# A change to a kernel

A Trainium2 kernel in raw Bass. Each change is traced through the code before it is run; then its result is given, and at the end why.

## The inputs

From the reference program:

~~~python
D_MODEL = 1024
BATCH = 1
SEQ = 512
DEPTH = 1
HEAD_DIM = 64
ATT_SLOTS = 8
DIL_PATTERNS = ((128, 1), (512, 4), (2048, 16))
N_DIL = 3
ATT_SUBHEADS = ATT_SLOTS * N_DIL
ATT_BLOCK = 128
ATT_Q = ATT_SUBHEADS * HEAD_DIM
ATT_KV = ATT_SLOTS * HEAD_DIM
ALIBI_MAX_EXP = 8.0
CONV_CH = 512
CONV_K = 31
MLSTM_HEADS = 4
MLSTM_DH = 128
MLSTM_W = MLSTM_HEADS * MLSTM_DH
MLSTM_CONV_K = 4
MLSTM_CHUNK = 128
N_BRANCH = 3
N_GROUPS_MOE = 4
EXPERTS_PER_GROUP = 8
N_EXPERTS = N_GROUPS_MOE * EXPERTS_PER_GROUP
TOP_K = 2
D_EXPERT = 256
MOE_BLOCK = 128
PLE_DIM = 256
EPS = 1e-6
SPLITS = (ATT_Q, ATT_KV, ATT_KV, 2 * CONV_CH, MLSTM_W, MLSTM_W, MLSTM_W, MLSTM_W,
          MLSTM_HEADS, MLSTM_HEADS, N_BRANCH * D_MODEL)
D_IN = sum(SPLITS)
SPLIT_IDX = tuple(int(c) for c in np.cumsum(SPLITS)[:-1])
kernel_name = "hybrid_dilated_conv_mlstm_hmoe"
~~~

The reference program's inputs, by name, type and shape:

~~~text
x: float32 [1, 512, 1024]
p: float32 [1, 1, 512, 256]
g_mix: float32 [1, 1024]
w_in: float32 [1, 1024, 8712]
conv_w: float32 [1, 31, 512]
conv_b: float32 [1, 512]
conv_ln_g: float32 [1, 512]
conv_ln_b: float32 [1, 512]
mlstm_conv_w: float32 [1, 4, 1024]
mlstm_conv_b: float32 [1, 1024]
mlstm_i_bias: float32 [1, 4]
mlstm_f_bias: float32 [1, 4]
w_br_att: float32 [1, 512, 1024]
w_br_conv: float32 [1, 512, 1024]
w_br_mlstm: float32 [1, 512, 1024]
w_out: float32 [1, 1024, 1024]
g_ffn: float32 [1, 1024]
w_router_g: float32 [1, 1024, 4]
b_router_g: float32 [1, 4]
w_router_e: float32 [1, 1024, 32]
b_router_e: float32 [1, 32]
w_exp_gate: float32 [1, 32, 1024, 256]
w_exp_up: float32 [1, 32, 1024, 256]
w_exp_down: float32 [1, 32, 256, 1024]
g_ple: float32 [1, 1024]
w_ple_gate: float32 [1, 1024, 1024]
w_ple_proj: float32 [1, 256, 1024]
g_final: float32 [1024]
~~~

## The kernel

This version passes the check below. Parts that the changes do not touch are left out, as marked.

~~~python
from contextlib import ExitStack
import numpy as np
import concourse.bass as bass
from concourse import mybir
F32 = mybir.dt.float32
F32R = mybir.dt.float32r
I32 = mybir.dt.int32
ALU = mybir.AluOpType
ACT = mybir.ActivationFunctionType
AXX = mybir.AxisListType.X
P = 128
D = 1024
SEQ = 512
T = SEQ // P
KD = D // P
# ... lines 16 to 19 left out
ROUNDS = 4
CH = 512
CONV_K = 31
MCONV_K = 4
DH = 128
# ... lines 25 to 28 left out
EPS = 1e-6
BLK = 64
M_AT = (0, 4 * P, 7 * P, 9 * P)
CM_CREDIT = 4
FREE = 1
# ... lines 34 to 39 left out
RING = 7
# ... lines 41 to 43 left out
_C = {}
# ... lines 45 to 52 left out
G_MIX, G_FFN, G_PLE, CONV_W, CONV_B, LN_G, LN_B, MCONV, EPS_COL, IF_BIAS, NCHAN = (
    0, 8, 16, 24, 148, 152, 156, 160, 200, 201, 202)
def constants():
    c = np.zeros((P, NCONST), np.float32)
    def put(name, value):
        at, n = _C[name]
# ... lines 59 to 86 left out
def build(nc, x, consts, chan, g_mix, r_bias, g_final, w_cm, w_tm, w_if, w_gate, w_branch, w_out,
          w_router, w_expert, w_pg, w_pp, pT, out):
    normed = nc.dram_tensor("normed", [SEQ, D], F32, kind="Internal").ap()
    expert_rows = nc.dram_tensor("expert_rows", [2 * SEQ, D], F32, kind="Internal").ap()
    x2_rows = nc.dram_tensor("x2_rows", [SEQ, D], F32, kind="Internal").ap()
    bound_rows = nc.dram_tensor("bound_rows", [4 * SEQ], F32, kind="Internal").ap()
    with ExitStack() as ctx:
# ... lines 94 to 97 left out
        def sem(name):
            return ctx.enter_context(nc.semaphore(name))
        x_sb = sb("x_sb", [P, T, D])
# ... lines 101 to 105 left out
        arena = sb("arena", [P, 128 * 256])
        def parts_in(name, tensor, shape, skip=0):
            return nc.alloc_sbuf_tensor_at(name, shape, F32R, offset=offset_of[tensor] + 4 * skip)
        x_parts = parts_in("x_parts", "x_sb", [P, T * D])
        hT_parts = parts_in("hT_parts", "hT", [P, KD, SEQ])
        mT_parts = parts_in("mT_parts", "mT", [P, KD, SEQ])
# ... lines 112 to 115 left out
        small = sb("small", [P, 96])
        banks = [ctx.enter_context(nc.psum_tensor(f"bank{i}", [P, 512], F32)) for i in range(8)]
        PA, PB, S_1, S_4, S_16, TR, OUT, MM = banks
        def const(name, rows=P):
            at, n = _C[name]
            return cst[0:rows, at:at + n]
        ident, ones = const("ident"), const("ones")
        class Place:
            def __init__(self, kib, memory=arena):
                self.at = int(kib * 256)
                self.memory = memory
            def take(self, *shape):
                n = int(np.prod(shape))
                piece = self.memory[:, self.at:self.at + n]
                self.at += n
                assert self.at <= 128 * 256
                names = "abc"[:len(shape)]
                if len(shape) > 1:
                    piece = piece.rearrange(f"p ({' '.join(names)}) -> p {' '.join(names)}",
                                            **dict(zip(names, shape)))
                return piece
        pl = Place(0)
        bias = pl.take(2, 1280)
        bias_flat = arena[:, 0:2560]
# ... lines 140 to 152 left out
        pl = Place(76)
# ... lines 154 to 162 left out
        sgo = pl.take(T, P)
        assert pl.at + KD * P <= 128 * 256
        cm_high_b = parts_in("cm_high_b", "arena", [P, KD * P], -(-pl.at // 8) * 8)[:, :]
        rows = Place(20).take(5, SEQ)
        xn = Place(4).take(T, D)
        gmix_row = Place(33).take(D)
        if_sum, forget, forget_log = (Place(10 + 2 * i).take(SEQ) for i in range(3))
# ... lines 170 to 176 stand in the diff
        rst = pl.take(SEQ)
        lnr = pl.take(SEQ)
# ... lines 179 to 191 stand in the diff
        pg_w = [Place(0).take(4096), Place(24).take(4096)]
        pg_low = [parts_in("pg_low0", "arena", [P, 4096])[:, :], parts_in("pg_low1", "arena", [P, 4096], 24 * 256)[:, :]]
        pg_high = [parts_in("pg_high0", "yT", [P, 4096])[:, :], parts_in("pg_high1", "arena", [P, 4096], 40 * 256)[:, :]]
        work = cst[:, 5 * P:5 * P + 1792]
        xT = [work[:, b * 512:(b + 1) * 512].rearrange("p (k h s) -> p k h s", k=KD // 2, h=2) for b in range(2)]
        h_high, h_low = mT_parts, hT_parts
        wtm_high = x_parts[:, 0:3 * D].rearrange("p (k c) -> p k c", k=KD)
# ... lines 199 to 203 left out
        wtm_low = Place(16, low_parts).take(KD, 3 * P)
        wg_low = [Place(at, low_parts).take(3, KD * P) for at in (0, 18)]
        wb_low = [Place(at, low_parts).take(3, 4 * P) for at in (12, 30)]
        y_high = [Place(at, y_parts).take(ROUNDS, SEQ) for at in (14, 0, 22)]
        wb_high = [x_parts[:, 3 * D:3 * D + 512], x_parts[:, 3 * D + 512:4 * D], Place(30, y_parts).take(4 * P)]
        hx = [work[:, 1024 + b * P:1024 + (b + 1) * P].rearrange("p (j s) -> p j s", j=2) for b in range(2)]
        sgx = [work[:, 1280 + b * P:1280 + (b + 1) * P] for b in range(2)]
# ... lines 211 to 222 stand in the diff
        yr = [mflat[:, (ROWS + b) * 512:(ROWS + b + 1) * 512] for b in range(ROWS)]
        normed_halves = normed.rearrange("s (h c) -> (s h) c", h=2)
        expert_halves = expert_rows.rearrange("s (h c) -> (s h) c", h=2)
        GU, HT, Y, HIT, HIT_WEIGHT, OVER_HIT = (MM, S_1), S_4, (OUT, S_16), PA, S_16, PB
# ... lines 227 to 255 left out
        ss, rr, ss2, rr2, ss3, rr3, ss4, rr4 = (small[:, 4 * i:4 * i + 4] for i in range(8))
        mx3 = small[:, 32:38].rearrange("p (b g) -> p b g", b=2)
        nmx = small[:, 38:40]
        den = small[:, 40:48]
# ... lines 260 to 265 stand in the diff
        x_loaded = [sem(f"x_loaded{t}") for t in range(T)]
        chan_loaded = sem("chan_loaded")
# ... lines 268 to 273 left out
        rooted = sem("rooted")
# ... lines 275 to 286 left out
        x2_spilled = sem("x2_spilled")
# ... lines 288 to 292 left out
        rounded = sem("rounded")
# ... lines 294 to 297 left out
        gate_split = sem("gate_split")
# ... lines 299 to 342 left out
        branch_done = sem("branch_done")
        gate_read = sem("gate_read")
        branch_read = sem("branch_read")
        merge_step = sem("merge_step")
        merged = sem("merged")
        wo_loaded = sem("wo_loaded")
        x2_mm = sem("x2_mm")
        x2_ready = sem("x2_ready")
        x2_squared = sem("x2_squared")
        n2_ready = sem("n2_ready")
# ... lines 353 to 359 stand in the diff
        slots_ready = sem("slots_ready")
        table_ready = sem("table_ready")
# ... lines 362 to 364 left out
        we_loaded = [sem(f"we_loaded{b}") for b in range(RING)]
# ... lines 366 to 397 left out
        CONV_IN_UNIT = (15, 18, 21, 23, 25, 27, 29, 30, 31)
        CONV_LAST_ROUND = (15, 20, 25, 29, 31, 31, 31, 31, 31)
# ... lines 400 to 406 stand in the diff
        @block.sync
        def _(sp):
            sp.dma_start(chn[:, :], chan).then_inc(chan_loaded, 16)
            for t in range(T):
                sp.dma_start(x_sb[:, t, :], x[t * P:(t + 1) * P, :]).then_inc(x_loaded[t], 16)
# ... lines 412 to 414 left out
            def column_weights(r, n):
                sp.wait_ge(cm_done, r * CM_ORDER + n + 1)
# ... lines 417 to 448 left out
            sp.wait_ge(cm_done, CM_CREDIT + ROUNDS * CM_ORDER)
            gate_weights(0, 0)
            sp.wait_ge(tm_done, ROUNDS * T)
            branch_weights(0, 0)
            sp.wait_ge(y_ready, FREE + 2 * ROUNDS)
# ... lines 454 to 459 stand in the diff
            sp.dma_start(wo, w_out).then_inc(wo_loaded, 16)
            for dt in range(KD - 2):
                sp.wait_ge(branch_done, 3 * (dt + 1))
# ... lines 463 to 503 stand in the diff
                    sp.wait_ge(up_done, 1)
                    up_weights(n)
                if n + 1 < NEXP:
                    sp.wait_ge(up_done, n + 2 - RING)
                    up_weights(n + 1)
                if n >= EARLY:
                    sp.wait_ge(down_done, n + 1 - RING)
                    down_weights(n)
            def x2_row_back(t):
                sp.dma_start(x_sb[:, t, :], x2_rows[t * P:(t + 1) * P, :]).then_inc(rows_loaded[t], 16)
# ... lines 514 to 525 left out
            sp.dma_start(gfin_sb, g_final.partition_broadcast(P)).then_inc(params_loaded, 16)
            sp.wait_ge(routed, 1)
            n_over = sp.value_load(ctl[0:1, 0:1], min_val=0, max_val=MAX_OVER)
            with sp.If(n_over > 0):
                with sp.Fori(0, MAX_OVER) as j:
                    with sp.If(j < n_over):
                        sp.wait_ge(down_done, NEXP + j)
                        e = sp.value_load(ctl[0:1, bass.ds(j + 1, 1)], min_val=0, max_val=NEXP - 1)
                        sp.dma_start(up_w[3], w_expert[e, :, 0:4096]).then_inc(ov_w, 16)
                        sp.dma_start(down_w[3], w_expert[e, :, 4096:6144]).then_inc(ov_w, 16)
# ... lines 536 to 540 left out
            for t in range(T):
                for cols in (slice(0, D),) if t < T - 1 else (slice(0, 512), slice(512, D)):
                    sp.wait_ge(out_ready, t + 1 + (cols.start > 0))
                    sp.dma_start(out[t * P:(t + 1) * P, cols], x_sb[:, t, cols]).then_inc(stored, 16)
            sp.wait_ge(stored, (T + 1) * 16)
        @block.scalar
        def _(act):
            roots = [0]
            def root(dst, total, squared, count):
                roots[0] += 1
                act.wait_ge(squared, count)
                act.activation(dst, total, ACT.Sqrt, scale=1.0 / D, bias=chn[:, EPS_COL:EPS_COL + 1]).then_inc(rooted, 1)
# ... lines 553 to 596 left out
            def tile_out(r, n):
                act.wait_ge(cm_done, CM_CREDIT + r * CM_ORDER + n + 1)
                dst, scale = {0: (raw[:, 0, MCONV_K - 1:], 1.0), 1: (raw[:, 1, MCONV_K - 1:], 1.0),
# ... lines 600 to 640 left out
            def exponents(r, u):
# ... lines 642 to 644 left out
                act.activation(sc[:, u % 2, 0:n], sc[:, u % 2, 0:n], ACT.Exp, bias=nmx[:, u % 2:u % 2 + 1],
                               accum_out=den[:, u:u + 1]).then_inc(exps_done, 1)
            def memory_weights(r, j):
                at, width = M_AT[j], (T - j) * P
                act.wait_ge(mbd_ready, r + 1)
                act.activation(wm[:, at:at + P], mbd[:, j * P:(j + 1) * P], ACT.Exp,
                               bias=ucol[:, j, r:r + 1], scale=-1.0).then_inc(m_weights, 1)
                if j < T - 1:
                    act.activation(wm[:, at + P:at + width], mb[:, r, (j + 1) * P:], ACT.Exp,
                                   bias=ucol[:, j, r:r + 1], scale=-1.0).then_inc(m_weights, 1)
# ... lines 655 to 683 left out
            def last_units(r):
                token_out(r, 0)
                for u in range(8):
# ... lines 687 to 702 left out
                    if u == 5:
                        act.wait_ge(y_ready, FREE + 2 * r)
                        act.activation(y_high[0][:, 0:r, :], yT[:, 0, 0:r, :], ACT.Copy).then_inc(y_rounded, 1)
# ... lines 706 to 711 left out
                    if u == 4:
                        for c in range(ROUNDS):
                            act.wait_ge(ln_step, c + 1)
                            act.activation(lnt[:, c], yT[:, 2, c, :], ACT.Square).then_inc(ln_act, 1)
                probs_copy(r, 7)
                act.activation(y_high[1][:, 0:r, :], yT[:, 1, 0:r, :], ACT.Copy).then_inc(y_rounded, 1)
                def conv_gate(c):
                    act.wait_ge(ln_step, 6 + c)
                    act.activation(sgl[:, c], yT[:, 2, c, :], ACT.Sigmoid, scale=chn[:, LN_G + c:LN_G + c + 1],
                                   bias=chn[:, LN_B + c:LN_B + c + 1]).then_inc(ln_act, 1)
# ... lines 722 to 724 left out
                act.wait_ge(y_ready, FREE + 2 * r + 1)
                act.activation(y_high[0][:, r, :], yT[:, 0, r, :], ACT.Copy).then_inc(y_rounded, 1)
# ... lines 727 to 729 left out
                act.wait_ge(y_ready, FREE + 2 * r + 2)
                act.activation(y_high[1][:, r, :], yT[:, 1, r, :], ACT.Copy).then_inc(y_rounded, 1)
# ... lines 732 to 747 left out
            projections(ROUNDS - 1)
            last_units(ROUNDS - 1)
# ... lines 750 to 757 stand in the diff
                    if dt == 0 and br == 1:
                        for c in range(ROUNDS):
# ... lines 760 to 768 left out
                    if br and dt and dt < KD - 1:
                        round_branch(dt + 1, br - 1)
# ... lines 771 to 792 stand in the diff
            act.activation(per[:, 0, 0, :], per[:, 0, 1, :], ACT.Exp).then_inc(act_step, 1)
# ... lines 794 to 796 left out
            def hidden_copy(n, b2):
                act.wait_ge(h_turned, n + 1)
                act.activation(hx[b2], HT[:, 0:P].rearrange("p (j s) -> p j s", j=2), ACT.Copy).then_inc(hx_ready, 1)
            def scale_rows(n, b2, slot, scattered):
# ... lines 801 to 803 left out
                act.activation(yr[slot], Y[b2][:, :], ACT.Copy, scale=table_w(n)).then_inc(y_scaled, 1)
            act.wait_ge(table_ready, 2)
            def round_pg(k):
                b, part = k // 4, slice(k % 4 * D, (k % 4 + 1) * D)
                if k % 4 == 0:
                    act.wait_ge(pg_loaded[b], 16)
                act.activation(pg_high[b][:, part], pg_w[b][:, part], ACT.Copy,
                               scale=chn[:, G_PLE + k:G_PLE + k + 1]).then_inc(rounded, 1)
# ... lines 812 to 824 left out
            def ple_out(t):
                act.wait_ge(ple_mm, 2 * t + 1)
                act.activation(ple_rows[t][:, 0:512], PA[:, :], ACT.Copy).then_inc(ple_copied[0], 1)
# ... lines 828 to 878 left out
        def _(pe):
            def mm(out, lhsT, rhs, start=True, stop=True):
                return pe.matmul(out, lhsT, rhs, start=start, stop=stop)
# ... lines 882 to 977 left out
            def merge_gate(dt, br, first=0, end=KD):
                s = dt % 2
                pe.wait_ge(gate_split, 3 * dt + br + 1)
                if dt:
                    pe.wait_ge(gate_read, 3 * (dt - 1) + br + 1)
                for k in range(first, end):
                    part = slice(k * P, (k + 1) * P)
                    last = split_product((PA, PB, S_16)[br][:, :], gate_high[br][:, part], wg_low[s][:, br, part],
                                         h_high[:, k, :], h_low[:, k, :], k == 0, k == KD - 1)
                if end == KD:
                    last.then_inc(gate_done, 1)
            def merge_branch(dt, br):
                s = dt % 2
                if dt == 0:
                    pe.wait_ge(y_split, (3, 4, 4 + ROUNDS)[br])
                else:
                    pe.wait_ge(branch_read, 3 * (dt - 1) + br + 1)
                pe.wait_ge(branch_split, 3 * dt + br + 1)
                for k in range(4):
                    part = slice(k * P, (k + 1) * P)
                    last = split_product((S_1, S_4, OUT)[br][:, :], wb_high[br][:, part], wb_low[s][:, br, part],
                                         y_high[br][:, k, :], y_low[:, br, k, :], k == 0, k == 3)
                last.then_inc(branch_done, 1)
# ... lines 1001 to 1034 left out
            def memory_out(r):
                pe.wait_ge(negmax_ready, r * 8 + 8)
                pe.wait_ge(m_weighted, (r + 1) * T)
                for i in range(T):
                    bank, at = (S_1, S_4)[i // 2], (i % 2) * (DH + 1)
# ... lines 1040 to 1051 left out
            def attention_turn(r):
                pe.wait_ge(att_out, FREE + 2 * r + 2)
# ... lines 1054 to 1076 left out
            merge_gate(0, 2, 0, KD // 2)
            memory_turn(ROUNDS - 1)
            merge_gate(0, 2, KD // 2, KD)
# ... lines 1080 to 1097 stand in the diff
                for half in range(2):
                    if t:
                        pe.wait_ge(read, 2 * t + half - 1)
                    for k in range(4):
# ... lines 1102 to 1150 stand in the diff
            for q in range(T):
                last = mm(TR[:, (q + 1) * NEXP:(T + 1) * NEXP], ones,
                          tmp[:, q, :].unsqueeze(1).to_broadcast([P, T - q, NEXP]), False, q == T - 1)
            last.then_inc(routing_mm, 1)
            def by_slot(bank, at, slots, entries, a):
                for side in range(2):
                    last = mm(bank[side * BLK:(side + 1) * BLK, at], slots[:, a, :], entries, a == 0, a == 2 * T - 1)
# ... lines 1158 to 1191 left out
            def down(n, b2, w, y_free):
                pe.wait_ge(hx_ready, n + 1)
                y_free()
                for j in range(2):
                    for side in range(2):
                        at = j * 1024 + side * 512
# ... lines 1198 to 1201 left out
            turn_block(0, 0, rows_gathered[0], 16, first=True)
            def expert_down(n):
                if n == RING:
# ... lines 1205 to 1211 stand in the diff
                    slot = (n + 1) % ROWS
                    turn_block(n + 1, slot, rows_gathered[slot], ((n + 1) // ROWS + 1) * 16)
# ... lines 1214 to 1233 left out
            with pe.If(n_over > 0):
                with pe.Fori(0, MAX_OVER) as j:
                    with pe.If(j < n_over):
                        turn_block(NEXP + j, 0, ov_gathered, (j + 1) * 16)
                        pe.wait_ge(ov_w, (j + 1) * 32)
                        up(NEXP + j, 0, up_w[3], lambda: pe.wait_ge(h_swished, NEXP + j))
                        turn_hidden(NEXP + j, 0)
                        down(NEXP + j, 0, down_w[3], lambda: pe.wait_ge(y_scaled, NEXP + j))
            pe.wait_ge(y_scaled, NEXP)
            turn_rows(0, x3_ready, 1, x3_turned, h3_split)
            for t in range(T):
                pe.wait_ge(h_rounded, KD + 2 * (t + 1))
                if t == 0:
                    pe.wait_ge(rounded, PG_ROUNDED + KD)
                for half in range(2):
# ... lines 1249 to 1253 left out
                    bank, tokens = (PA, PB, S_1, S_4)[n % 4], slice(t * P, (t + 1) * P)
                    def weights(parts, k):
                        at = (k % 4) * D + half * 512
                        return parts[k // 4][:, at:at + 512]
                    for k in range(KD):
                        mm(bank[:, :], h_high[:, k, tokens], weights(pg_high, k), k == 0, False)
# ... lines 1260 to 1262 left out
                        pe.wait_ge(h3_split, 2 * (t + 1))
                    for k in range(KD):
# ... lines 1265 to 1271 stand in the diff
                        turn_rows(t + 1, x3_ready, t + 2, x3_turned, h3_split)
        @block.vector
        def _(dve):
# ... lines 1275 to 1279 left out
            dve.memset(small[:, 94:95], 1.0).then_inc(cell_set, 1)
# ... lines 1281 to 1293 left out
            def rstd(root, total, done=None, offset=EPS):
                rooted_seen[0] += 1
                dve.wait_ge(rooted, rooted_seen[0])
                chain(dve.tensor_scalar(total, total, 1.0 / D, offset, ALU.mult, ALU.add))
                chain(dve.reciprocal(root, root))
                chain(dve.tensor_tensor(total, total, root, ALU.mult))
                chain(dve.tensor_tensor(total, total, root, ALU.mult))
                chain(dve.tensor_scalar(total, total, -0.5, 1.5, ALU.mult, ALU.add))
                last = dve.tensor_tensor(root, root, total, ALU.mult)
                if done:
                    last.then_inc(done[0], 1)
                    dve.wait_ge(*done)
                else:
                    chain(last)
# ... lines 1308 to 1310 left out
            def h_remainder(t):
                for half in range(2):
                    dve.wait_ge(h_rounded, 2 * t + half + 1)
                    part = (slice(None), slice(4 * half, 4 * half + 4), slice(t * P, (t + 1) * P))
                    dve.tensor_tensor(h_low[part], turn_banks[t][half][:, :].rearrange("p (k s) -> p k s", k=4),
                                      h_high[part].bitcast(F32), ALU.subtract).then_inc(h_split, 1)
# ... lines 1317 to 1439 left out
            def unit_bias(r, u):
# ... lines 1441 to 1448 left out
                for g, (bank, at, width, b0) in enumerate(((S_4, 0, n, 512 - n), (S_16, n, n, 1024 - n),
                                                           (S_1, 2 * n, near, 1280 - near))):
                    dve.tensor_tensor_reduce(out=sc[:, u % 2, at:at + width], in0=bank[:, 0:width],
                                             in1=bias[:, s, b0:b0 + width], scale=1.0, scalar=-3e38,
                                             op0=ALU.add, op1=ALU.max,
                                             accum_out=mx3[:, u % 2, g:g + 1]).then_inc(biased, 1)
# ... lines 1455 to 1457 left out
            def weigh_memory(r, j):
                dve.wait_ge(m_scores, r * T + j + 1)
                dve.wait_ge(m_weights, 7 * r + min(2 * (j + 1), 7))
                at, width = M_AT[j], (T - j) * P
# ... lines 1462 to 1482 left out
            def last_units(r):
                for u in range(8):
# ... lines 1485 to 1490 left out
                    if u == 4:
                        dve.wait_ge(ln_mm, 1)
                        for c in range(ROUNDS):
                            dve.tensor_tensor(yT[:, 2, c, :], yT[:, 2, c, :], PA[:, :], ALU.subtract).then_inc(ln_step, 1)
# ... lines 1495 to 1497 left out
                    if u == 6:
                        dve.wait_ge(ln_mm, 2)
                        dve.tensor_scalar(rst, PB[:, :], EPS, None, ALU.add).then_inc(ln_step, 1)
# ... lines 1501 to 1532 left out
            for c in range(ROUNDS):
                dve.wait_ge(y_rounded, 5 + c)
                dve.tensor_tensor(y_low[:, 2, c, :], yT[:, 2, c, :], y_high[2][:, c, :].bitcast(F32),
                                  ALU.subtract).then_inc(y_split, 1)
            branch_low(0, 2)
            def gated_branch(dt, br):
                dve.wait_ge(gate_read, 3 * dt + br + 1)
                dve.wait_ge(branch_done, 3 * dt + br + 1)
                dve.tensor_tensor(sgm[:, br], (S_1, S_4, OUT)[br][:, :], sgm[:, br], ALU.mult).then_inc(branch_read, 1)
# ... lines 1542 to 1557 stand in the diff
                    for br in range(2):
                        branch_low(1, br)
# ... lines 1560 to 1600 stand in the diff
                chain(dve.tensor_reduce(top, value, AXX, ALU.max))
                chain(dve.tensor_tensor(scratch, value, spread(top, [P, T, n], 2), ALU.is_equal))
# ... lines 1603 to 1619 left out
            dve.tensor_tensor(per[:, 0, 1, :], top_2, top_1, ALU.subtract).then_inc(picked, 1)
# ... lines 1621 to 1712 left out
            def pg_remainder(k):
                b, part = k // 4, slice(k % 4 * D, (k % 4 + 1) * D)
# ... lines 1715 to 1771 left out
        def _(pool):
# ... lines 1773 to 1842 left out
            pool.memset(small[:, 95:96], 0.0).then_inc(ov_all, 1)
def layout(a):
    f = lambda n: a[n][0]
    c = np.ascontiguousarray
    def tiles(w):
        return w.reshape(-1, P, w.shape[-1]).transpose(1, 0, 2)
    w = tiles(f("w_in"))
    cols = lambda at, n=P: w[:, :, at:at + n]
# ... lines 1851 to 1876 left out
    return {k: c(v) for k, v in {
# ... lines 1878 to 1883 left out
        "w_cm": np.stack([np.stack(x) for x in cm]).reshape(ROUNDS, 8, P, KD * P),
        "w_tm": np.stack(tm),
# ... lines 1886 to 1892 stand in the diff
        "w_pp": tiles(f("w_ple_proj")),
        "pT": tiles(f("p")[0].T),
# ... lines 1895 to 1909 left out
~~~

## The check

Each version is built for the chip and then run in the instruction-level simulator with its race detector on. The run must end, and the outputs must be finite and agree with the reference within bounds. A version can fail by a data race, a semaphore race, a deadlock, NaN or inf, wrong values, a read of memory that it has not written, or a refusal by the build. The simulator fills memory that was never written with NaN and refuses most reads of bytes that still belong to an earlier tile. The race detector takes semaphore waits and drains, with what follows from them, as order. Queue order serves between TensorE's matmuls and transposes, except in the row-tile case below; on another engine it does not order a compute instruction's write after an earlier compute instruction's read, whatever the distance. It also counts as data races, when nothing orders them, two engines on one PSUM bank and 32-partition quadrant, reads included; two matmuls from different row tiles of one tiling mode into one bank and quadrant; and two Pool instructions in which different Q7 cores both read or both write the same 16 partitions, the cores being counted from each operand's start partition. A wait on an engine's compute instruction covers its earlier compute instructions. Most reads of SBUF or PSUM bytes last written under another tensor's name are refused, padding included.

## Change 1, to the kernel above

~~~diff
--- before.py
+++ after.py
@@ -170,7 +170,7 @@
         w_if_low = Place(64).take(KD, 36)
         wg = [Place(48).take(3, KD * P), Place(66).take(3, KD * P)]
         wb = [Place(60).take(3, 4 * P), Place(78).take(3, 4 * P)]
-        wo = Place(88).take(KD, D)
+        wo = Place(88).take(2, KD, 512)
         lnt = Place(66).take(ROUNDS, SEQ)
         sgl = Place(92).take(ROUNDS, SEQ)
         pl = Place(112)
@@ -179,13 +179,13 @@
         sgm = Place(24).take(3, SEQ)
         merged_T = Place(0).take(KD, SEQ)
         yflat = yT[:, :, :, :].rearrange("p b r s -> p (b r s)")
-        n2 = yflat[:, 0:T * D].rearrange("p (t d) -> p t d", t=T)
         ple_rows = [Place(at, memory).take(D) for at, memory in ((16, yflat), (20, yflat), (16, arena), (20, arena))]
         x_flat = x_sb[:, :, :].rearrange("p t d -> p (t d)")
         hT_flat = hT[:, :, :].rearrange("p k s -> p (k s)")
-        up_w = [Place(16 + 24 * b).take(4096) for b in range(4)] + [Place(0).take(4096), yflat[:, 0:4096], hT_flat]
-        down_w = [Place(32 + 24 * b).take(2048) for b in range(4)] + [yflat[:, 4096:6144], x_flat[:, 0:2 * D], x_flat[:, 2 * D:4 * D]]
-        early_down = [Place(120).take(2048), Place(112).take(2048)]
+        up_w = [Place(16).take(4096), yflat[:, 0:4096]] + [Place(at).take(4096) for at in (48, 88, 0, 64)] + [hT_flat]
+        down_w = [Place(32).take(2048), yflat[:, 4096:6144]] + [Place(at).take(2048) for at in (40, 112, 104)]\
+            + [x_flat[:, 0:2 * D], x_flat[:, 2 * D:4 * D]]
+        early_down = [Place(120).take(2048), Place(80).take(2048)]
         EARLY = RING + len(early_down)
         def down_of(n):
             return early_down[n - RING] if RING <= n < EARLY else down_w[n % RING]
@@ -211,12 +211,17 @@
         hs = [work[:, 1536 + b * P:1536 + (b + 1) * P] for b in range(2)]
         pple_w = hT_flat[:, 0:2 * D].rearrange("p (k d) -> p k d", k=2)
         p_in = hT_flat[:, 2 * D:2 * D + 2 * SEQ].rearrange("p (k s) -> p k s", k=2)
-        junk1, junk2, junk3 = bias_flat[:, 0:D], work[:, 0:D], Place(72).take(D)
+        junk1, junk2, junk3 = bias_flat[:, 0:D], Place(80).take(512), Place(72).take(D)
+        n2 = [Place(84).take(D), work[:, 0:D]]
+        wo_high = [parts_in(f"wo_high{half}", "arena", [P, KD, 512], at * 256)[:, :, :] for half, at in enumerate((48, 64))]
+        wo_low = parts_in("wo_low", "arena", [P, 2, KD, 512], 88 * 256)
+        merged_low = parts_in("merged_low", "arena", [P, KD, SEQ])
+        merged_high = mT_parts
         sg6 = Place(76).take(2, D)
         pl = Place(96)
         yk01, yk23 = pl.take(2, 2, D), Place(56).take(2, 2, D)
         yk = [yk01[:, 0], yk01[:, 1], yk23[:, 0], yk23[:, 1]]
-        gfin_sb = pl.take(D)
+        gfin_sb = Place(84).take(D)
         turn_banks = ((PA, PB), (S_1, S_4), (S_16, TR), (OUT, MM))
         mflat = mT[:, :, :].rearrange("p k s -> p (k s)")
         xr = [mflat[:, b * 512:(b + 1) * 512] for b in range(ROWS)]
@@ -260,6 +265,7 @@
         rden = small[:, 48:56]
         ucol = sb("ucol", [P, T, 4])
         ecol = sb("ecol", [P, T, 4])
+        square_halves, mean_halves = small[:, 58:62], small[:, 62:66]
         first_square, first_mean = small[:, 56:57], small[:, 57:58]
         slope_now = sb("slope_now", [P, 6])
         md = sb("md", [P, 2, T])
@@ -353,7 +359,7 @@
         n2_stored = sem("n2_stored")
         x2_turned = sem("x2_turned")
         h2_ready = sem("h2_ready")
-        last_mean_ready = sem("last_mean_ready")
+        mean_ready = sem("mean_ready")
         last_root_ready = sem("last_root_ready")
         logits_done = sem("logits_done")
         routed = sem("routed")
@@ -400,7 +406,9 @@
         OVER_KNOWN = 10
         SCATTERED = NEXP // ROWS * 16
         CM_ORDER = 8
-        PG_ROUNDED = ROUNDS * (CM_ORDER + 1) + 3 * KD
+        WO_ROUNDED = ROUNDS * (CM_ORDER + 1) + 3 * KD
+        MERGED_ROUNDED, WO_REST_ROUNDED, PG_ROUNDED = (WO_ROUNDED + q * KD for q in (1, 2, 3))
+        WO_SPLIT, MERGED_SPLIT, WO_REST_SPLIT, PG_SPLIT = (3 * KD + q * KD for q in range(4))
         MEMORY, ATTENTION = 0, 1
         takes_wait = sb("takes_wait", [1, 4])
         block = ctx.enter_context(nc.Block())
@@ -454,6 +462,10 @@
             merge_weights(1, 1)
             def up_weights(n):
                 sp.dma_start(up_w[n % RING], w_expert[n, :, 0:4096]).then_inc(we_loaded[n % RING], 16)
+            def up_weights_in_halves(n):
+                for half in range(2):
+                    part = slice(half * 2048, (half + 1) * 2048)
+                    sp.dma_start(up_w[n % RING][:, part], w_expert[n, :, part]).then_inc(we_loaded[n % RING], 16)
             def down_weights(n):
                 sp.dma_start(down_of(n), w_expert[n, :, 4096:6144]).then_inc(early_loaded if RING <= n < EARLY else we_loaded[n % RING], 16)
             sp.wait_ge(yconv_ready, ROUNDS)
@@ -463,41 +475,45 @@
                 merge_weights(dt % 2, dt + 2)
             sp.wait_ge(gate_done, 3 * KD)
             for t in range(T):
+                if t == T - 1:
+                    sp.wait_ge(branch_done, 3 * KD - 1)
                 sp.dma_start(x_sb[:, t, :], x[t * P:(t + 1) * P, :]).then_inc(x_loaded[t], 16)
+            down_weights(RING)
             sp.wait_ge(merged, FREE + KD)
             for n in range(2):
                 up_weights(n)
                 down_weights(n)
-            down_weights(RING)
+            down_weights(2)
+            sp.wait_ge(x2_mm, T)
             up_weights(2)
-            down_weights(2)
-            down_weights(4)
-            def store_rows(t):
-                sp.wait_ge(x2_ready, 2 * (t + 1))
+            up_weights(3)
+            def store_x2(t):
+                sp.wait_ge(x2_ready, T + t + 1)
                 sp.dma_start(x2_rows[t * P:(t + 1) * P, :], x_sb[:, t, :]).then_inc(x2_spilled, 16)
+            def store_n2(t):
                 sp.wait_ge(n2_ready, t + 1)
-                sp.dma_start(normed[t * P:(t + 1) * P, :], n2[:, t, :]).then_inc(n2_stored, 16)
+                sp.dma_start(normed[t * P:(t + 1) * P, :], n2[t % 2]).then_inc(n2_stored, 16)
             for t in range(T - 1):
-                store_rows(t)
+                store_x2(t)
+                store_n2(t)
             sp.wait_ge(x2_spilled, (T - 1) * 16)
-            sp.wait_ge(x2_squared, 2)
-            sp.wait_ge(x2_turned, 4)
+            sp.wait_ge(x2_squared, T + 2)
+            sp.wait_ge(x2_turned, T + 2)
             down_weights(5)
             sp.wait_ge(x2_mm, 2 * T)
-            up_weights(3)
-            sp.wait_ge(x2_ready, 2 * T)
-            sp.dma_start(x2_rows[(T - 1) * P:T * P, :], x_sb[:, T - 1, :]).then_inc(x2_spilled, 16)
             down_weights(3)
-            sp.wait_ge(n2_ready, T)
-            sp.dma_start(normed[(T - 1) * P:T * P, :], n2[:, T - 1, :]).then_inc(n2_stored, 16)
-            up_weights(4)
+            store_x2(T - 1)
+            down_weights(4)
+            store_n2(T - 1)
+            up_weights_in_halves(4)
+            up_weights_in_halves(5)
             sp.wait_ge(logits_done, T)
-            up_weights(6)
-            sp.wait_ge(n2_stored, T * 16)
-            up_weights(5)
+            up_weights_in_halves(6)
             sp.wait_ge(x2_spilled, T * 16)
             sp.wait_ge(x2_turned, 2 * T)
             down_weights(6)
+            sp.wait_ge(x2_squared, 2 * T)
+            sp.wait_ge(n2_stored, T * 16)
             down_weights(RING + 1)
             for n in range(RING, NEXP):
                 if n == RING:
@@ -750,8 +766,18 @@
             def conv_rounded(c):
                 act.wait_ge(yconv_ready, c + 1)
                 act.activation(y_high[2][:, c, :], yT[:, 2, c, :], ACT.Copy).then_inc(y_rounded, 1)
+            def wo_rounding(half, first, end):
+                for k in range(first, end):
+                    act.activation(wo_high[half][:, k, :], wo[:, half, k, :], ACT.Copy).then_inc(rounded, 1)
+            def merged_rounding(dt):
+                act.wait_ge(merged, FREE + dt + 1)
+                act.activation(merged_high[:, dt, :], merged_T[:, dt, :], ACT.Copy).then_inc(rounded, 1)
             for dt in range(KD):
                 for br in range(3):
+                    if dt == KD - 1 and br < 2:
+                        act.wait_ge(wo_loaded, 16)
+                        act.wait_ge(branch_done, 3 * dt)
+                        wo_rounding(0, 4 * br, 4 * br + 4)
                     act.wait_ge(gate_done, dt * 3 + br + 1)
                     act.wait_ge(merged, FREE + dt)
                     act.activation(sgm[:, br], (PA, PB, S_16)[br][:, :], ACT.Sigmoid).then_inc(gate_read, 1)
@@ -771,22 +797,25 @@
                 if dt == 0:
                     for br in range(2):
                         round_branch(1, br)
-            for t in range(T - 1):
-                act.wait_ge(x2_ready, 2 * (t + 1))
-                if t:
-                    act.wait_ge(x2_squared, t)
-                act.activation(junk2, x_sb[:, t, :], ACT.Square, accum_out=ss2[:, t:t + 1]).then_inc(x2_squared, 1)
-                root(rr2[:, t:t + 1], ss2[:, t:t + 1], x2_squared, t + 1)
-            for half, total in enumerate((first_square, ss2[:, T - 1:T])):
-                cols = slice(half * 512, (half + 1) * 512)
-                act.wait_ge(x2_ready, 2 * (T - 1) + half + 1)
-                act.wait_ge(x2_squared, T - 1 + half)
-                act.activation(junk2[:, cols], x_sb[:, T - 1, cols], ACT.Square, accum_out=total).then_inc(x2_squared, 1)
-            act.wait_ge(x2_squared, T + 1)
-            act.wait_ge(last_mean_ready, 1)
-            act.activation(rr2[:, T - 1:T], ss2[:, T - 1:T], ACT.Sqrt, scale=1.0 / D, bias=first_mean).then_inc(rooted, 1)
+            for dt in range(KD):
+                merged_rounding(dt)
+            act.wait_ge(branch_done, 3 * KD)
+            wo_rounding(1, 0, KD)
+            for i in range(2 * T):
+                t, total = i % T, (square_halves, ss2)[i // T]
+                act.wait_ge(x2_ready, i + 1)
+                if i:
+                    act.wait_ge(x2_squared, i)
+                act.activation(junk2, x_sb[:, t, i // T * 512:(i // T + 1) * 512], ACT.Square,
+                               accum_out=total[:, t:t + 1]).then_inc(x2_squared, 1)
+                if i >= T:
+                    act.wait_ge(x2_squared, i + 1)
+                    act.wait_ge(mean_ready, 1)
+                    act.activation(rr2[:, t:t + 1], ss2[:, t:t + 1], ACT.Sqrt, scale=1.0 / D,
+                                   bias=mean_halves[:, t:t + 1]).then_inc(rooted, 1)
             act.wait_ge(last_root_ready, 1)
-            act.activation(n2[:, T - 1, :], x_sb[:, T - 1, :], ACT.Copy, scale=rr2[:, T - 1:T]).then_inc(n2_ready, 1)
+            act.wait_ge(n2_stored, (T - 1) * 16)
+            act.activation(n2[(T - 1) % 2], x_sb[:, T - 1, :], ACT.Copy, scale=rr2[:, T - 1:T]).then_inc(n2_ready, 1)
             act.wait_ge(picked, 1)
             act.activation(t4[:, :, :], t4[:, :, :], ACT.Exp).then_inc(act_step, 1)
             act.wait_ge(picked, 3)
@@ -1080,18 +1109,36 @@
             attention_turn(ROUNDS - 1)
             for br in range(3):
                 merge_branch(0, br)
-            for dt in range(1, KD):
+            for dt in range(1, KD - 1):
                 for br in range(3):
                     merge_gate(dt, br)
                     merge_branch(dt, br)
-            def project(t, half, first=0, end=KD):
-                n = 2 * t + half
-                if n >= 4 and first == 0:
-                    pe.wait_ge(x2_ready, n - 3)
-                for k in range(first, end):
-                    last = mm((PA, PB, S_1, S_4)[n % 4][:, :], merged_T[:, k, t * P:(t + 1) * P],
-                              wo[:, k, half * 512:(half + 1) * 512], k == 0, k == KD - 1)
-                if end == KD:
+            for br in range(3):
+                merge_gate(KD - 1, br)
+            for br in range(3):
+                merge_branch(KD - 1, br)
+            by_part = [(part, k) for part in range(3) for k in range(KD)]
+            last_tile_last = sorted(by_part, key=lambda q: (q[1] == KD - 1, q))
+            def project(i, first=0, end=3 * KD):
+                half, tokens = i // T, slice(i % T * P, (i % T + 1) * P)
+                bank = (PA, PB, S_1, S_4)[i % 4]
+                if i >= T and first == 0:
+                    pe.wait_ge(x2_ready, i - 3)
+                if i == T:
+                    pe.wait_ge(rounded, WO_REST_ROUNDED + KD)
+                for n, (part, k) in list(enumerate(last_tile_last if i == 0 else by_part))[first:end]:
+                    if i == 0 and part == 0:
+                        pe.wait_ge(rounded, MERGED_ROUNDED + k + 1)
+                    if i == 0 and part == 1 and k in (0, KD - 1):
+                        pe.wait_ge(gate_split, WO_SPLIT + KD)
+                    if i == 0 and part == 2:
+                        pe.wait_ge(gate_split, MERGED_SPLIT + k + 1)
+                    if i == T and n == KD:
+                        pe.wait_ge(gate_split, WO_REST_SPLIT + KD)
+                    last = mm(bank[:, :], (merged_high, merged_high, merged_low)[part][:, k, tokens],
+                              (wo_high[half][:, k, :], wo_low[:, half, k, :], wo_high[half][:, k, :])[part],
+                              n == 0, n == 3 * KD - 1)
+                if end == 3 * KD:
                     last.then_inc(x2_mm, 1)
             def turn_rows(t, rows_ready, value, done, read):
                 pe.wait_ge(rows_ready, value)
@@ -1102,49 +1149,42 @@
                         last = pe.transpose((S_16, OUT)[half][:, k * P:(k + 1) * P],
                                             x_sb[:, t, (4 * half + k) * P:(4 * half + k + 1) * P], ident)
                     last.then_inc(done, 1)
-            def turn_half(t, half):
-                pe.wait_ge(x2_ready, 2 * t + half + 1)
-                if t:
-                    pe.wait_ge(h2_ready, 2 * t + half - 1)
+            def turn_half(i):
+                t, half = i % T, i // T
+                pe.wait_ge(x2_ready, i + 1)
+                if i >= 2:
+                    pe.wait_ge(h2_ready, i - 1)
                 for k in range(4):
-                    last = pe.transpose((S_16, OUT)[half][:, k * P:(k + 1) * P],
+                    last = pe.transpose((S_16, OUT)[i % 2][:, k * P:(k + 1) * P],
                                         x_sb[:, t, (4 * half + k) * P:(4 * half + k + 1) * P], ident)
                 last.then_inc(x2_turned, 1)
             def router(t, half):
-                pe.wait_ge(h2_ready, 2 * t + half + 1)
+                pe.wait_ge(h2_ready, T * half + t + 1)
                 for k in range(4 * half, 4 * half + 4):
                     last = mm(logits_in(t), hT[:, k, t * P:(t + 1) * P], wr_sb[:, k, :],
                               k == 0, k == KD - 1)
                 if half:
                     last.then_inc(logits_done, 1)
-            pe.wait_ge(wo_loaded, 16)
-            pe.wait_ge(merged, FREE + KD)
             pe.wait_ge(params_loaded, 32)
-            project(0, 0)
-            project(0, 1)
-            project(1, 0)
-            turn_half(0, 0)
-            turn_half(0, 1)
-            project(1, 1)
+            pe.wait_ge(gate_read, 3 * KD)
+            project(0)
+            project(1)
+            turn_half(0)
+            for i in range(2, 7):
+                project(i)
+                turn_half(i - 1)
             router(0, 0)
             router(0, 1)
-            project(2, 0)
-            turn_half(1, 0)
-            turn_half(1, 1)
-            project(2, 1)
+            project(7, 0, 12)
+            turn_half(6)
             router(1, 0)
             router(1, 1)
-            project(3, 0)
-            turn_half(2, 0)
-            turn_half(2, 1)
-            project(3, 1, 0, 3)
+            project(7, 12, 20)
             router(2, 0)
             router(2, 1)
-            turn_half(3, 0)
-            project(3, 1, 3, 7)
             router(3, 0)
-            project(3, 1, 7, KD)
-            turn_half(3, 1)
+            project(7, 20)
+            turn_half(7)
             router(3, 1)
             pe.wait_ge(picked, 2)
             mm(TR[:, 0:(T + 1) * NEXP], const("upper"), tmp[:, 0:T + 1, :], True, False)
@@ -1205,7 +1245,7 @@
                     pe.wait_ge(early_loaded, 32)
                 down(n, n % 2, down_of(n), nothing if n < 2 else lambda: pe.wait_ge(y_scaled, n - 1))
             for n in range(NEXP):
-                pe.wait_ge(we_loaded[n % RING], (n // RING + 1) * 32 - (16 if n >= RING and n % RING < 2 else 0))
+                pe.wait_ge(we_loaded[n % RING], (n // RING + 1) * 32 + (16 if n % RING in (4, 5, 6) else 0) - (16 if n >= RING and n % RING < 2 else 0))
                 up(n, n % 2, up_w[n % RING], nothing if n < 2 else lambda: pe.wait_ge(h_swished, n - 1),
                    between=(lambda: turn_hidden(n - 1, (n - 1) % 2)) if n else None)
                 if n + 1 < NEXP:
@@ -1265,7 +1305,7 @@
                         mm(bank[:, :], h_low[:, k, tokens], weights(pg_high, k), False, False)
                     for k in range(KD):
                         if n == 0:
-                            pe.wait_ge(gate_split, 3 * KD + k + 1)
+                            pe.wait_ge(gate_split, PG_SPLIT + k + 1)
                         last = mm(bank[:, :], h_high[:, k, tokens], weights(pg_low, k), False, k == KD - 1)
                     last.then_inc(pg_mm, 1)
                     if half == 0 and 0 < t < T - 1:
@@ -1542,16 +1582,32 @@
                 if br == 1:
                     dve.wait_ge(branch_read, 3 * dt + 2)
                     dve.tensor_tensor(sgm[:, 0], sgm[:, 0], sgm[:, 1], ALU.add).then_inc(merge_step, 1)
+            def wo_remainder(half, first, end):
+                for k in range(first, end):
+                    dve.wait_ge(rounded, (WO_ROUNDED, WO_REST_ROUNDED)[half] + k + 1)
+                    dve.tensor_tensor(wo_low[:, half, k, :], wo[:, half, k, :], wo_high[half][:, k, :].bitcast(F32),
+                                      ALU.subtract).then_inc(gate_split, 1)
+            def merged_remainder(dt):
+                dve.wait_ge(rounded, MERGED_ROUNDED + dt + 1)
+                dve.tensor_tensor(merged_low[:, dt, :], merged_T[:, dt, :], merged_high[:, dt, :].bitcast(F32),
+                                  ALU.subtract).then_inc(gate_split, 1)
             for dt in range(KD):
                 for br in range(3):
                     if 1 <= dt < KD - 1:
                         dve.wait_ge(gate_read, 3 * dt + br + 1)
                         gate_tile((dt + 1) // 2, (dt + 1) % 2, br)
+                    if dt == KD - 1 and br == 0:
+                        wo_remainder(0, 0, 4)
                     if br == 0 and dt:
                         branch_low(dt, 2)
+                    if dt == KD - 1 and br == 0:
+                        wo_remainder(0, 4, KD)
                     if br and 1 <= dt < KD - 1:
                         branch_low(dt + 1, br - 1)
                     gated_branch(dt, br)
+                    if dt == KD - 1 and br < 2:
+                        for q in ((0, 1, 2), (3, 4, 5, 6))[br]:
+                            merged_remainder(q)
                     if dt == 0:
                         gate_tile(0, 1, br)
                 if dt == 0:
@@ -1560,41 +1616,51 @@
                 dve.wait_ge(branch_read, 3 * dt + 3)
                 dve.wait_ge(merge_step, dt + 1)
                 dve.tensor_tensor(merged_T[:, dt, :], sgm[:, 0], sgm[:, 2], ALU.add).then_inc(merged, 1)
-            def add_x2(t, half):
-                dve.wait_ge(x2_mm, 2 * t + half + 1)
+            def add_x2(i):
+                t, half = i % T, i // T
+                dve.wait_ge(x2_mm, i + 1)
                 if half == 0:
                     dve.wait_ge(x_loaded[t], 32)
                 part = x_sb[:, t, half * 512:(half + 1) * 512]
-                dve.tensor_tensor(part, part, (PA, PB, S_1, S_4)[(2 * t + half) % 4][:, :], ALU.add).then_inc(x2_ready, 1)
-            def h2_half(t, half):
-                dve.wait_ge(x2_turned, 2 * t + half + 1)
+                dve.tensor_tensor(part, part, (PA, PB, S_1, S_4)[i % 4][:, :], ALU.add).then_inc(x2_ready, 1)
+            def h2_half(i):
+                t, half = i % T, i // T
+                dve.wait_ge(x2_turned, i + 1)
                 dve.tensor_tensor(hT[:, 4 * half:4 * half + 4, t * P:(t + 1) * P],
-                                  (S_16, OUT)[half][:, :].rearrange("p (k s) -> p k s", k=4),
+                                  (S_16, OUT)[i % 2][:, :].rearrange("p (k s) -> p k s", k=4),
                                   chn[:, G_FFN + 4 * half:G_FFN + 4 * half + 4].unsqueeze(2).to_broadcast([P, 4, P]),
                                   ALU.mult).then_inc(h2_ready, 1)
+            def normed_row(t):
+                rstd(rr2[:, t:t + 1], ss2[:, t:t + 1], offset=mean_halves[:, t:t + 1])
+                if t >= 2:
+                    dve.wait_ge(n2_stored, t * 16)
+                dve.tensor_scalar(n2[t % 2], x_sb[:, t, :], rr2[:, t:t + 1], None, ALU.mult).then_inc(n2_ready, 1)
             def logits(t):
                 dve.wait_ge(logits_done, t + 1)
                 return dve.scalar_tensor_tensor(rl[:, t, :], logits_in(t), rr2[:, t:t + 1],
                                                 r_b[:, :], ALU.mult, ALU.add)
+            merged_remainder(KD - 1)
             dve.wait_ge(params_loaded, N_PARAMS * 16)
             dve.memset(tmp[:, T, :], 0.0)
-            for t in range(T):
-                add_x2(t, 0)
-                if t:
-                    h2_half(t - 1, 0)
-                    h2_half(t - 1, 1)
-                    rstd(rr2[:, t - 1:t], ss2[:, t - 1:t])
-                    dve.tensor_scalar(n2[:, t - 1, :], x_sb[:, t - 1, :], rr2[:, t - 1:t], None, ALU.mult).then_inc(n2_ready, 1)
-                if t == T - 1:
-                    h2_half(t, 0)
+            for i in range(2 * T):
+                add_x2(i)
+                if i:
+                    if i < 2 * T - 1:
+                        h2_half(i - 1)
+                if i < 3:
+                    wo_remainder(1, *((0, 3), (3, 6), (6, KD))[i])
+                if i == T:
                     dve.wait_ge(x2_squared, T)
-                    dve.tensor_scalar(first_mean, first_square, 1.0 / D, EPS, ALU.mult, ALU.add).then_inc(last_mean_ready, 1)
-                    dve.wait_ge(last_mean_ready, 1)
-                    for q in range(T - 1):
+                    dve.tensor_scalar(mean_halves, square_halves, 1.0 / D, EPS, ALU.mult, ALU.add).then_inc(mean_ready, 1)
+                    dve.wait_ge(mean_ready, 1)
+                if T <= i < 2 * T - 1:
+                    normed_row(i - T)
+                if i == 2 * T - 2:
+                    h2_half(i)
+                    for q in (2, 0, 1):
                         logits(q)
-                add_x2(t, 1)
-            h2_half(T - 1, 1)
-            rstd(rr2[:, T - 1:T], ss2[:, T - 1:T], (last_root_ready, 1), offset=first_mean)
+            h2_half(2 * T - 1)
+            rstd(rr2[:, T - 1:T], ss2[:, T - 1:T], (last_root_ready, 1), offset=mean_halves[:, T - 1:T])
             def spread(ap, shape, axis):
                 return ap.unsqueeze(axis).to_broadcast(shape)
             def first_max(onehot, value, rev, scratch, top, n):
@@ -1886,7 +1952,7 @@
         "w_if": w_if.reshape(P, -1),
         "w_gate": np.stack([np.stack(x, 1) for x in gate]).reshape(KD, P, 3, KD * P),
         "w_branch": np.stack([np.stack(x, 1) for x in branch]).reshape(KD, P, 3, 4 * P),
-        "w_out": tiles(f("w_out")),
+        "w_out": tiles(f("w_out")).reshape(P, KD, 2, 512).transpose(0, 2, 1, 3),
         "w_router": tiles(np.concatenate([f("w_router_g"), f("w_router_e")], -1)),
         "w_expert": experts,
         "w_pg": tiles(f("w_ple_gate")).reshape(P, 2, -1).transpose(1, 0, 2),
~~~

### Trace

1. Hunks in order.
 - `wo` becomes (2, KD, 512) at arena 88..120 KiB.
 - `n2` leaves yflat. `up_w`, `down_w` and `early_down` are remapped.
 - `junk2` goes to 80..82. `n2` becomes two rows, 84..88 and work[0:D]. `wo_high` is 48..64 and 64..80, `wo_low` 88..120, `merged_low` 0..16, and `merged_high` is mT. `gfin_sb` goes to 84..88.
 - small[58:66] is added, and `mean_ready` replaces `last_mean_ready`.
 - Counter bases for `rounded` and `gate_split` are added.
 - SP load and store order changes, with half loads for slots 4, 5 and 6.
 - ACT gains wo and merged rounding, and squares by half.
 - PE takes dt=7 gates first, then branches; the projection has 3 parts, ordered by half.
 - The PE wait count for expert weights and the pg offset change.
 - DVE gains remainders, `normed_row` and a new logits order.
 - The host layout of w_out changes.

2. Counters. WO_ROUNDED = 4*9+24 = 60, then 68, 76, 84. ACT increments wo half 0 (8), merged (8), wo half 1 (8), then pg. `gate_split` bases are 24, 32, 40, 48. DVE increments in the same order: `wo_remainder(0,..)`, merged 0..6 inside dt=7, merged 7 after the loop, then `wo_remainder(1,..)` in i=0..2. All are issued by one engine each, and the totals match.

3. Does dt=7 deadlock? ACT at br 0 waits `branch_done` 21, which is `merge_branch(6,2)` and lies before the dt=7 gates on PE. It rounds k 0..3 (rounded 61..64), and DVE's first `wo_remainder` waits for exactly those. ACT then needs gate_done 22 and merged FREE+7. PE reaches gate (7,0) with old waits only, and merged for dt=6 precedes DVE's remainder. DVE's k 4..7 follow ACT br 1, which needs no later DVE result. `merged_remainder(0)` sits after `gated_branch(7,0)`; it needs rounded 69, from ACT after gate_done 24, and PE runs all three gates before any branch. Merged 7 is rounded after `merged` FREE+8 and its remainder comes after that. No cycle is visible.

4. Do the new high and low tensors overwrite live bytes? wo_high[0] at 48..64 covers wg[0] 48..60 and part of wb[0] 60..66. Their last use is dt=6, and branch_done 21 implies the dt=6 splits. wo_high[1] at 64..80 covers wg[1] and wb[1] bytes, and ACT first waits `branch_done` 24. merged_high overwrites h_high in mT. PE's last read of h_high is gate (7,2), and ACT has waited gate_done 24. wo_low and merged_low are written in place by the instruction that reads the arena bytes, after ACT's rounding read, ordered by `rounded`. Names agree: PE reads under the parts' names, and later DMAs rewrite under arena names.

5. x reload. Gates now finish before the branches, so gate_done 24 no longer covers wb_high[0] and wb_high[1] in x tile 3. The line `sp.wait_ge(branch_done, 3 * KD - 1)` at t=3 requires branches (7,0) and (7,1), which restores the cover.

6. PE projection. i=0 runs k 0..6 of parts 0, 1 and 2, then k=7 of each. start is at n=0 and stop at n=23, so there is one group in the bank. Part 1 waits gate_split 32 and part 2 waits 33+k. PA is free by `gate_read` 24; S_1, S_4 and OUT are free by project(0)'s wait on rounded 76, hence merged FREE+8. i=4 waits x2_ready 1, rounded 84 and, at n=8, gate_split 48. DVE gives 48 after add_x2(2) and needs x2_mm 3 and turned 2 from PE, so it closes. Middle trip: project(5) waits x2_ready 2, and turn_half(4) waits x2_ready 5 and h2_ready 3, the reader of S_16 two trips earlier. Last: project(7) waits x2_ready 4 on S_4, and turn_half(7) waits x2_ready 8 and h2_ready 6 on OUT. These hold.

7. Logits. `turn_half(6)` now stands before router(1) and router(2), so DVE after h2_half(6) could read a logits bank while PE writes it. The order `for q in (2, 0, 1)` waits logits_done 3 first, which orders routers 0..2. router(3,0) may still be in flight; its bank comes from `logits_in`, which is left out. In the printed old code router(3,0) also ran unordered beside the reads of 0..2, so a shared bank would already have collided there. The new concurrency is no wider.

8. Norm. ACT squares i=0..3 into square_halves. DVE forms mean_halves after x2_squared 4, and ACT's roots wait mean_ready. Four rooted increments meet four rstd calls. The sum is square/D plus first half/D plus EPS, which is the right mean. n2 row 2 waits n2_stored 32, when only two stores have been issued; row 3 waits 48, with three issued. SP reaches store_n2(1) from x2_ready 6 and n2_ready 2, both before DVE's row 2. No deadlock and no mixed count.

9. Weight loads. Slot 0 (16..40), slot 1 (yT) and down 2 (40..48) follow merged FREE+8. up 2 at 48..64 and up 3 at 88..104 follow x2_mm 4, after the last reads of wo half 0. down 3 at 112..120, down 4 at 104..112, up 4 at 0..16 and up 5 at 64..80 follow x2_mm 8. down 5 over x tiles 0 and 1 waits spilled 48, squared 6 and turned 6, and n2_ready 3 covers the row reads. down 6 has ACT's reads covered by n2_ready 4. early_down[1] at 80..88 waits squared 8 and n2_stored 64. early_down[0] at 120..128 is now loaded before `merged`, after gate_done 24 and branch_done 23. The printed last-round temporaries `rst` and `lnr` end at 116, below it.

10. Wait counts. Slot 4, n=4: 16+16+16 = 48, and the formula gives 32+16. n=11: 80 and 80. Slot 0, n=7: 32+16 = 48, formula 64-16. n=14: 80, formula 96-16. Each reload follows PE's consumption, so a sum reaches its value only in full.

11. Late reuse. gfin_sb had to leave 112, since overflow down_w[3] is now 112..120; 84..88 is clear of it. pg_high[0] on yT now lies over slot 1, whose last expert is 29, where it was slot 5 with last expert 26. pg_high[1] at 40..56 now meets slot 2, last expert 30, where it was slot 1. ple_rows[0] and [1] lie over down_w[1], last 29, formerly down_w[4], last 25. The places where ACT calls `round_pg` and `ple_out` are left out, so this can neither be closed nor shown to fail. Slots 4 and 0 under pg_w and slot 6 under pple_w keep their experts.

12. Other unseen parts: whether small[58:66] has another user, and whether routing scratch lies in work[0:D] while the last n2 row is stored. Host layout: (P, KD, 2, 512) transposed to (P, 2, KD, 512) matches `wo`. The mean scalar is a [P,1] pointer, the same form as first_mean, and legal.

13. No fault follows from the printed lines. The riskiest printed access is the reload of x tile 3 over wb_high, closed by `sp.wait_ge(branch_done, 3 * KD - 1)`. The remaining danger is a data race in the late reuse of yT and 40..56 by pg and ple. The forecast is a pass, with that race as the alternative.

Verdict before the run: it passes the check (chance of passing: 70 in 100).

### Result

The version passed the check. It also gave the right result on a Trainium2 chip.

## Why change 1 passed

A near version failed with a data race:

~~~text
PsumBankConflict: PSUM bank conflict (core 0): DVE READ(bank5) and the earlier PE WRITE(bank5) both use PSUM bank 5, partitions 0-31, and nothing orders them: the earlier instruction is PE instruction #2654 and engine DVE is only synchronized with PE instructions through #2632.
Prior Instruction I-4609 :  PE Matmult out=[dt.float32@bank5_set+292:[[512, 128], [1, 36]]] in=[dt.float32@wr_sb_set+180:[[288, 128], [1, 36]], dt.float32@hT_set+2688:[[4096, 128], [1, 128]]] start_tensor_calc=False stop_tensor_calc=False tile_size=(128, 128) tile_position=(0, 0) 
[cut]
~~~

From that version to this one:

~~~diff
--- before.py
+++ after.py
@@ -1657,8 +1657,7 @@
                     normed_row(i - T)
                 if i == 2 * T - 2:
-                    logits(0)
                     h2_half(i)
-                    logits(1)
-                    logits(2)
+                    for q in (2, 0, 1):
+                        logits(q)
             h2_half(2 * T - 1)
             rstd(rr2[:, T - 1:T], ss2[:, T - 1:T], (last_root_ready, 1), offset=mean_halves[:, T - 1:T])
~~~

The easiest break was the DVE read of the logits. Before the change, `h2_half(t, 0)` at t = 3 waited `x2_turned` 7, and PE issued that turn after `router(2, 1)`, so routers 0 to 2 were finished before `logits(0)`. Now `turn_half(6)` stands before `router(1, 0)`, so `x2_turned` 7 covers `router(0, 1)` only, and `logits(q)` must bring its own order.

The near version ran `logits(0)` first, with only `logits_done` 1. The message names the pair: a DVE read of bank5 and a PE matmul reading `wr_sb_set+180` and `hT_set+2688`. Since 180 = 5·36 and 2688 = 5·512 + 128, this is k = 5 of tile 1, hence `router(1, 1)`. DVE was synchronized only through PE #2632, the write is #2654. The message does not name the reader, but the numbers fit `logits(0)`: 22 instructions are the 12 of `project(7, 0, 12)`, 4 of `turn_half(6)`, 4 of `router(1, 0)` and 2 of `router(1, 1)`, so DVE had waited only for the end of `router(0, 1)`, which is `logits_done` 1.

`for q in (2, 0, 1)` waits `logits_done` 3 first, and a wait on an engine's compute instruction covers its earlier compute instructions, so all three routers have finished. `router(3, 0)` may still run then; the clean run suggests that its bank differs, as `logits_in` is left out. The deciding rule, bank and quadrant rather than address, is in the message, and the Trainium skill's PSUM page states it for silicon. The near version on a chip: not run.

The trace in hindsight. The forecast was right. Step 7 decided it: it saw that `turn_half(6)` moved ahead of `router(1)` and that "waits logits_done 3 first" orders routers 0 to 2. The recount gives the same bases (60, 68, 76, 84 and 24, 32, 40, 48) and the same sums for slots 0 and 4.

Steps 7, 11 and 12 rested on left-out lines: the bank from `logits_in`, the places of `round_pg` and `ple_out`, and other users of small[58:66] and work[0:D]. The clean run settles these for the detector. Step 13 ranked the reload of x tile 3 as riskiest, while the near failure lay in step 7's place.

To carry over. When PE work is reordered so that a transpose moves ahead of matmuls into a bank that DVE reads, check which semaphore value now covers the last of those matmuls, because unwritten columns of the same PSUM bank and quadrant conflict too.
